# A change to a kernel

A Trainium2 kernel in Tile for eight cores. Each change is traced through the code before it is run; then its result is given, and at the end why.

## The inputs

From the reference program:

~~~python
D_MODEL = 1024
BATCH = 1
SEQ = 2048
DEPTH = 1
D_MIX = D_MODEL
D_CONV = D_MIX // 2
D_REC = D_MIX - D_CONV
CONV_WIDTH = 31
REC_EXPAND = 128
REC_HEADS = D_REC // REC_EXPAND
REC_DK = REC_EXPAND
REC_DV = D_REC // REC_HEADS
CHUNK = 64
D_IN = 2 * D_CONV + 4 * D_REC
IN_SPLITS = (D_CONV, 2 * D_CONV, 2 * D_CONV + D_REC, 2 * D_CONV + 2 * D_REC, 2 * D_CONV + 3 * D_REC)
N_GROUPS = 4
EXPERTS_PER_GROUP = 8
N_EXPERTS = N_GROUPS * EXPERTS_PER_GROUP
TOP_K = 2
D_EXPERT = D_MODEL // 4
EXPERT_BLOCK = 128
EPS = 1e-6
kernel_name = "hybrid_conv_hgrn2_hmoe_adaln"
_drawn_inputs = setup_float32
def setup_float32(seed: int = 0) -> dict:
    key = jax.random.key(0)
    ks = jax.random.split(key, 24)
    nrm = jax.random.normal
    f32 = jnp.float32
    L, D = DEPTH, D_MODEL
    return {
        "x": nrm(ks[0], (BATCH, SEQ, D), f32),
        "c": nrm(ks[1], (BATCH, D), f32),
        "w_ada": nrm(ks[2], (L, D, 6 * D), f32) * (0.5 * D ** -0.5),
        "b_ada": nrm(ks[3], (L, 6 * D), f32) * 0.01,
        "g_pre_mix": 1.0 + 0.01 * nrm(ks[4], (L, D), f32),
        "g_post_mix": 1.0 + 0.01 * nrm(ks[5], (L, D), f32),
        "w_in": nrm(ks[6], (L, D, D_IN), f32) * D ** -0.5,
        "dw_kernel": nrm(ks[7], (L, CONV_WIDTH, D_CONV), f32) * CONV_WIDTH ** -0.5,
        "dw_bias": nrm(ks[8], (L, D_CONV), f32) * 0.01,
        "conv_ln_gain": 1.0 + 0.01 * nrm(ks[9], (L, D_CONV), f32),
        "conv_ln_bias": nrm(ks[10], (L, D_CONV), f32) * 0.01,
        "lb_logits": nrm(ks[11], (L + 1, D_REC), f32) * 0.1,
        "rec_norm_gain": 1.0 + 0.01 * nrm(ks[12], (L, REC_DV), f32),
        "w_out": nrm(ks[13], (L, D_MIX, D), f32) * D_MIX ** -0.5,
        "g_pre_ffn": 1.0 + 0.01 * nrm(ks[14], (L, D), f32),
        "g_post_ffn": 1.0 + 0.01 * nrm(ks[15], (L, D), f32),
        "w_router_group": nrm(ks[16], (L, D, N_GROUPS), f32) * D ** -0.5,
        "b_router_group": nrm(ks[17], (L, N_GROUPS), f32) * 0.01,
        "w_router_expert": nrm(ks[18], (L, D, N_EXPERTS), f32) * D ** -0.5,
        "b_router_expert": nrm(ks[19], (L, N_EXPERTS), f32) * 0.01,
        "w_gate": nrm(ks[20], (L, N_EXPERTS, D, D_EXPERT), f32) * D ** -0.5,
        "w_up": nrm(ks[21], (L, N_EXPERTS, D, D_EXPERT), f32) * D ** -0.5,
        "w_down": nrm(ks[22], (L, N_EXPERTS, D_EXPERT, D), f32) * D_EXPERT ** -0.5,
    }
def setup_float32(seed=0):
    import zlib
    import numpy as np
    out = dict(_drawn_inputs(seed))
    spreads = {}
    factors = {'g_post_mix': 3.306,
     'dw_bias': 2.996,
     'conv_ln_gain': 3.862,
     'conv_ln_bias': 3.623,
     'lb_logits': 3.434,
     'rec_norm_gain': 3.389,
     'g_post_ffn': 8.0,
     'b_router_expert': 2.958}
    for name, (base, spread) in spreads.items():
        noise = np.random.default_rng([zlib.crc32(name.encode()), seed]).standard_normal(out[name].shape)
        drawn = base * np.exp(spread * noise) if base else spread * noise
        out[name] = __import__('jax').numpy.asarray(drawn.astype(out[name].dtype))
    for name, factor in factors.items():
        out[name] = (out[name] * factor).astype(out[name].dtype)
    return out
def setup_inputs():
    return {k: jnp.asarray(v).astype(jnp.bfloat16) for k, v in setup_float32(0).items()}
~~~

## The kernel

This version passes the check below. Parts that the changes do not touch are left out, as marked.

~~~python
import numpy as np
from contextlib import ExitStack
import concourse.bass as bass
from concourse.libnrt import PhysicalAddress, logical_to_physical_core_id
from concourse.replica_groups import get_dma_mask_from_physical
from concourse.kernels.custom_comms.operand import DstId, remote_transfer
from concourse import mybir
A = mybir.AluOpType
AF = mybir.ActivationFunctionType
AX = mybir.AxisListType
ET = mybir.EngineType
f32, f32r, f16, bf, i32, u32 = (
    mybir.dt.float32, mybir.dt.float32r, mybir.dt.float16,
    mybir.dt.bfloat16, mybir.dt.int32, mybir.dt.uint32,
)
G8 = [list(range(8))]
NB = 19
NBU = 9
EPS = 1e-6
DBG = None
def input_shard_spec():
    c = ("core_a", "core_b", "hbm")
    return {"w_ada": (None, None, c), "b_ada": (None, c)}
def kernel(tc, ins, outs):
    nc = tc.nc
    V, S, PE, GP, SY = nc.vector, nc.scalar, nc.tensor, nc.gpsimd, nc.sync
    def dbg(name, ap, dt=f32):
        if DBG is not None:
            DBG(nc, name, ap, dt)
# ... lines 30 to 49 left out
    pid = nc.sync.partition_id()
    with ExitStack() as es:
        cp = es.enter_context(tc.sbuf_pool(name="cp", bufs=1))
        dp = es.enter_context(tc.tile_pool(name="dp", bufs=1, space=bass.MemoryType.DRAM))
        psA = es.enter_context(tc.psum_pool(name="psA", bufs=4))
        psB = es.enter_context(tc.psum_pool(name="psB", bufs=4))
        def pA(shape=(128, 512), dt=f32):
            return psA.tile(list(shape), dt, name="pa")
        def pB(shape=(128, 512), dt=f32):
            return psB.tile(list(shape), dt, name="pb")
        S.preload_act_table_set("natural_log_exp_and_others")
        ct_ = cp.tile([128, const_np.shape[1]], f32, name="const_t")
        core = cp.tile([128, 24], f32, name="core_t")
        W = cp.tile([128, 6, 8, 512], bf, name="W")
        hall = dp.tile([2, 8, 128, 1024], bf, name="hall")
        Z = nc.dram_tensor("Zret", [2048, 1024], bf)
        Rb = [dp.tile([8, 128, 1024], bf, name=f"Rb{a}") for a in range(2)]
        rowd = dp.tile([4096], f32, name="rowd")
        u_d = [dp.tile([2, 128, 592], f16, name=f"u_d{i}") for i in range(2)]
        rowc = cp.tile([8, 128], bf, name="rowc")
        rowa = cp.tile([22, 128], bf, name="rowa")
        rowt = cp.tile([37, 128], bf, name="rowt")
        def flat(n):
            src = ins[n]
            return src[tuple(slice(None) for _ in src.shape)].flatten().rearrange("(k p) -> k p", p=128)
        rp_ = es.enter_context(tc.sbuf_pool(name="rp_", bufs=1))
        mx = es.enter_context(ExitStack())
        mp = mx.enter_context(tc.sbuf_pool(name="mp", bufs=1))
        p1s = ExitStack()
        xo = mp.tile([128, 2, 1024], bf, name="xo")
        p1 = p1s.enter_context(tc.sbuf_pool(name="p1", bufs=1))
        wada = p1.tile([128, 8, 768], bf, name="wada")
        xh = p1.tile([32, 1024], bf, name="xh")
        SY.dma_start(out=rowc[:], in_=flat("c"))
        SY.dma_start(out=xh[:], in_=ins["x"][0, bass.ds(((pid + 7) % 8) * 256 + 224, 32), :])
        SY.dma_start(out=xo[:], in_=ins["x"][0, bass.ds(pid * 256, 256), :].rearrange("(a p) c -> p a c", p=128))
        S.dma_start(out=ct_[:], in_=const_d[:, :])
# ... lines 87 to 89 left out
        S.dma_start(out=rowa[0:6, :], in_=flat("b_ada"))
        S.dma_start(out=rowa[6:14, :], in_=flat("g_pre_mix"))
        S.dma_start(out=rowa[14:22, :], in_=flat("lb_logits"))
        wi_src = ins["w_in"][0].rearrange("(k p) n -> p k n", p=128)
        def load_w(eng, sl):
            i = (3, 4, 0, 1, 2, 5)[sl]
            eng.dma_start(out=W[:, sl], in_=wi_src[:, :, i * 512:(i + 1) * 512])
        load_w(SY, 0)
        SY.dma_start(out=core[:], in_=core_d[bass.ds(pid, 1), :].partition_broadcast(128))
        wF, wI, wCV, wCG, wQ, wG = (W[:, i] for i in range(6))
        dwr = p1.tile([8, 4, 512], bf, name="dwr")
        V.memset(dwr[:], 0.0)
        GP.dma_start(out=dwr[0:7], in_=ins["dw_kernel"][0, 0:28, :].rearrange("(g j) c -> g j c", j=4))
        GP.dma_start(out=dwr[7:8, 0:3], in_=ins["dw_kernel"][0, 28:31, :].rearrange("(g j) c -> g j c", j=3))
# ... lines 104 to 109 left out
        wr = cp.tile([128, 8, 36], bf, name="wr")
        brow = cp.tile([128, 36], bf, name="brow")
        GP.dma_start(out=wr[:, :, 0:4], in_=ins["w_router_group"][0].rearrange("(k p) n -> p k n", p=128))
        GP.dma_start(out=wr[:, :, 4:36], in_=ins["w_router_expert"][0].rearrange("(k p) n -> p k n", p=128))
        GP.dma_start(out=brow[:, 0:4], in_=ins["b_router_group"][0:1, :].partition_broadcast(128))
        GP.dma_start(out=brow[:, 4:36], in_=ins["b_router_expert"][0:1, :].partition_broadcast(128))
        ident, causal, upper, iota = (ct_[:, i * 128:(i + 1) * 128] for i in range(4))
        tokid, reset16, tlc, repm = ct_[:, 512:528], ct_[:, 528:592], ct_[:, 592:594], ct_[:, 594:626]
        ident_b = cp.tile([128, 128], bf, name="ident_b")
        V.tensor_copy(ident_b[:], ident)
        eps_t = cp.tile([128, 1], f32, name="eps_t")
        V.memset(eps_t[:], EPS)
        ones_r = cp.tile([128, 2, 128], f32r, name="ones_r")
        ones_f = cp.tile([128, 2, 128], f32, name="ones_f")
        V.memset(ones_f[:, 0, :], 1.0 / 512.0)
        V.memset(ones_f[:, 1, :], 1.0 / 128.0)
        V.tensor_copy(ones_r[:], ones_f[:])
        def rstd_of(out, in_, scale):
            S.activation(out, in_, AF.Ln, bias=eps_t[:, 0:1], scale=scale)
            S.activation(out, out, AF.Exp, scale=-0.5)
        def sigmoid(out, in_, scale=-1.0, bias=0.0):
            S.activation(out, in_, AF.Exp, scale=scale, bias=bias)
            S.activation(out, out, AF.Ln, bias=1.0)
            S.activation(out, out, AF.Exp, scale=-1.0)
        mods = cp.tile([128, 8, 6], f32, name="mods")
        x2 = cp.tile([128, 2, 1024], f32, name="x2")
        W32 = cp.tile([128, 2, 4, 8], f32, name="W32")
        sel32 = cp.tile([128, 2, 4, 8], f32, name="sel32")
        cps_ = pA([128, 8], bf)
        PE.transpose(cps_[:], rowc[:], ident_b[0:8, 0:8])
        cv_ = p1.tile([128, 8], f32, name="cv_")
        V.tensor_copy(cv_[:], cps_[:])
        cnd = p1.tile([128, 8], f32, name="cnd")
        sigmoid(cnd[:], cv_[:])
        V.tensor_mul(cnd[:], cnd[:], cv_[:])
        chl = p1.tile([128, 8, 2], f16, name="chl")
# ... lines 146 to 153 left out
        vec = cp.tile([128, 2, 37], f32, name="vec")
        V.tensor_copy(vec[:, 0, 0:22], va_ps[:])
        def vc(n, k):
            j, o_ = off[n]
            return vec[:, j, o_:o_ + k]
        mo_l = p1.tile([128, 6], f32, name="mo_l")
        V.tensor_add(mo_l[:], mo_ps[:, :, 0], vc("b_ada", 6))
        V.tensor_add(mo_l[:], mo_l[:], mo_ps[:, :, 1])
        def gate_w(sl):
            V.tensor_copy(W[0:1, sl, 0, 0:1], mods[0:1, 0, 0:1])
# ... lines 164 to 169 left out
        ss = mp.tile([128, 3], f32, name="ss")
        junk = p1.tile([128, 1024], bf, name="junk")
# ... lines 172 to 176 left out
        xnT = p1.tile([128, 8, 288], f32, name="xnT")
        xn = [p1.tile([128, 1024], f32, name=f"xn{a}") for a in range(2)]
        xnh = p1.tile([32, 1024], f32, name="xnh")
# ... lines 180 to 189 left out
        a1 = mp.tile([128, 8], f32, name="a1")
        V.scalar_tensor_tensor(a1[:], mf[:, 8:16], 1.0, vc("g_pre_mix", 8), A.add, A.mult)
        hT = mp.tile([128, 2, 8, 288], f16, name="hT")
# ... lines 193 to 195 left out
        for k in range(8):
            V.tensor_sub(hT[:, 1, k, :], xnT[:, k, :], hT[:, 0, k, :])
        def proj(out, w, c0, halo=False):
            for j in range(2):
                for k in range(8):
                    PE.matmul(out, w[:, k, c0:c0 + 128], hT[:, j, k, (0 if halo else 32):288],
                              start=(k == 0 and j == 0), stop=(k == 7 and j == 1))
        dwr2 = p1.tile([8, 16, 4, 32], bf, name="dwr2")
# ... lines 204 to 207 left out
        dwc = mp.tile([128, 16, 8], f32, name="dwc")
        S.copy(dwc[:], dw_ps[:])
        wst = mp.tile([128, 16, 8, 32], bf, name="wst")
        lbv = mp.tile([128, 4], f32, name="lbv")
        oml = mp.tile([128, 4], f32, name="oml")
        noml = mp.tile([128, 4], f32, name="noml")
# ... lines 214 to 218 left out
        msk = mp.tile([128, 512], f32, name="msk")
# ... lines 220 to 222 left out
        p2 = mx.enter_context(tc.sbuf_pool(name="p2", bufs=1))
        tw = mx.enter_context(tc.sbuf_pool(name="tw", bufs=2))
        def big(nm, dt=f32, tag=None):
            return p2.tile([128, 4, 256], dt, name=nm, tag=tag or nm)
        def two(t, j):
            return t[:, 2 * j:2 * j + 2, :].rearrange("p h c -> p (h c)")
        def ch(ap):
            return ap.rearrange("p (n c) -> p n c", c=64)
        eb, ki, ke = big("eb"), big("ki"), big("ke")
        aL = mp.tile([128, 4, 4], f32, name="aL")
        for hp in range(2):
# ... lines 234 to 236 left out
            e1 = tw.tile([128, 512], f32, name="e1")
            sigmoid(e1[:], pf[:])
            lf = tw.tile([128, 512], f32, name="lf")
            kk_ = two(ki, hp)
            for j in range(2):
                h = 2 * hp + j
                sl = slice(j * 256, (j + 1) * 256)
                S.activation(lf[:, sl], e1[:, sl], AF.Ln, scale=oml[:, h:h + 1], bias=lbv[:, h:h + 1])
                V.tensor_scalar(kk_[:, sl], e1[:, sl], noml[:, h:h + 1], oml[:, h:h + 1], A.mult, A.add)
            bt = tw.tile([128, 512], f32, name="bt")
            V.tensor_tensor_scan(bt[:], msk[:], lf[:], 0.0, A.mult, A.add)
            ebp = two(eb, hp)
            S.activation(ebp, bt[:], AF.Exp)
            S.activation(bt[:], bt[:], AF.Exp, scale=-1.0)
            V.tensor_mul(kk_, kk_, bt[:])
            V.tensor_copy(aL[:, 2 * hp:2 * hp + 2, :].rearrange("p h n -> p (h n)"), ch(ebp)[:, :, 63])
            V.tensor_mul(ch(two(ke, hp)), ch(kk_), ch(ebp)[:, :, 63:64].to_broadcast([128, 8, 64]))
        vv = p2.tile([128, 2, 512], f32, name="vv")
        for a in range(2):
            pi = pA()
            for j in range(2):
                for k in range(8):
                    PE.matmul(pi[:], hT[:, j, k, 32 + a * 128:160 + a * 128], wI[:, k, :],
                              start=(k == 0 and j == 0), stop=(k == 7 and j == 1))
            S.copy(vv[:, a, :], pi[:])
        wo_src = ins["w_out"][0].rearrange("(k p) n -> p k n", p=128)
        for i in range(2):
            SY.dma_start(out=W[:, i], in_=wo_src[:, :, i * 512:(i + 1) * 512])
        wo = [W[:, 0], W[:, 1]]
        for t in range(16):
            GP.tensor_mul(wst[:, t], dwc[:, t].unsqueeze(2).to_broadcast([128, 8, 32]),
                          repm.unsqueeze(1).to_broadcast([128, 8, 32]))
        u = mp.tile([128, 4, 2, 296], f16, name="u")
        V.memset(u[:, :, :, 288:296], 0.0)
        urep = [p2.tile([128, 8, 588], f16, name=f"urep{i}") for i in range(2)]
        def conv_in(T):
            pg, pv = pA(), pA()
            proj(pg[:, 0:288], wCG, T * 128, True)
            proj(pv[:, 0:288], wCV, T * 128, True)
            e = tw.tile([128, 512], f32, name="e1")
            sigmoid(e[:, 0:288], pg[:, 0:288])
            V.tensor_mul(e[:, 0:288], pv[:, 0:288], e[:, 0:288])
            V.tensor_scalar_mul(e[:, 0:32], e[:, 0:32], core[:, 0:1])
            V.tensor_copy(u[:, T, 0, 0:288], e[:, 0:288])
            V.tensor_sub(u[:, T, 1, 0:288], e[:, 0:288], u[:, T, 0, 0:288])
            if T % 2:
                i = T // 2
                SY.dma_start(out=u_d[i][:].rearrange("t p s -> p t s"), in_=u[:, T - 1:T + 1].rearrange("p t h s -> p t (h s)"))
                for j in range(4):
                    SY.dma_start(out=urep[i][32 * j:32 * j + 32], in_=u_d[i][:].rearrange("t (q c) s -> c (t q) s", q=4)[:, :, j:j + 588])
        cA = mp.tile([128, 4, 5], f32, name="cA")
        cAx = mp.tile([128, 2, 8], f32, name="cAx")
        keT = p2.tile([128, 2, 4, 128], f32, name="keT")
        L = [p2.tile([128, 4, 128], f32, name=f"L{n}") for n in range(3)]
        pay = p2.tile([128, 516], f32, name="pay")
        L.append(pay[:, 0:512].rearrange("p (h e) -> p h e", h=4))
        def states():
# ... lines 294 to 298 left out
            for a in range(2):
                tp = pB()
                for h in range(4):
                    PE.transpose(tp[:, h * 128:(h + 1) * 128], ke[:, h, a * 128:(a + 1) * 128], ident)
                S.copy(keT[:, a, :, :].rearrange("p h d -> p (h d)"), tp[:])
            for n in range(4):
                cps = pB()
                a, r0 = n // 2, (n % 2) * 64
                for h in range(4):
                    PE.matmul(cps[:, h * 128:(h + 1) * 128], keT[r0:r0 + 64, a, h, :], vv[r0:r0 + 64, a, h * 128:(h + 1) * 128],
                              start=True, stop=True)
                cv = cps[:].rearrange("p (h e) -> p h e", h=4)
                if n == 0:
                    S.copy(L[0][:], cv)
                else:
                    for h in range(4):
                        V.scalar_tensor_tensor(L[n][:, h, :], L[n - 1][:, h, :], aL[:, h, n:n + 1], cv[:, h, :], A.mult, A.add)
        conv_in(0)
        states()
        evs = p2.tile([128, 8, 516], f32, name="evs")
        with tc.collective(replica_groups=G8, shared_outs=[evs[:]], sems=1) as cc:
            inc = cc.remote_dma_broadcast_einops(evs[:], pay[:], remote_sem=cc.sems[0], repeat="R p c -> S p R c")
            cc.wait_inc(cc.sems[0], inc, acquire=[evs[:]])
        vt_ps = pB([128, 37], bf)
        PE.transpose(vt_ps[:], rowt[:], ident_b[0:37, 0:37])
        V.tensor_copy(vec[:, 1, :], vt_ps[:])
        cols = cp.tile([128, 4, 8], f32, name="cols")
        V.tensor_mul(cols[:, 0, :], mf[:, 16:24], vc("g_post_mix", 8))
        V.scalar_tensor_tensor(cols[:, 1, :], mf[:, 32:40], 1.0, vc("g_pre_ffn", 8), A.add, A.mult)
        V.tensor_copy(cols[:, 2, :], mf[:, 24:32])
        V.tensor_mul(cols[:, 3, :], mf[:, 40:48], vc("g_post_ffn", 8))
        rp = pB([32, 128])
        PE.transpose(rp[:], cols[:].rearrange("p a k -> p (a k)"), ident)
        rs = mp.tile([32, 128], f32, name="rs")
        V.tensor_copy(rs[:], rp[:])
        SY.dma_start(out=rowd[:].rearrange("(k p) -> k p", p=128), in_=rs[:])
        def rowbc(pool, i, **kw):
            t = pool.tile([128, 1024], f32, name=f"rowb{i}", **kw)
            SY.dma_start(out=t[:], in_=rowd[i * 1024:(i + 1) * 1024].unsqueeze(0).partition_broadcast(128))
            return t
        for T in range(1, 4):
            conv_in(T)
        qd = big("qd")
        for hp in range(2):
            pq = pA()
            for j in range(2):
                proj(pq[:, j * 256:(j + 1) * 256], wQ, (2 * hp + j) * 128)
            e1 = tw.tile([128, 512], f32, name="e1")
            sigmoid(e1[:], pq[:])
            V.tensor_mul(e1[:], pq[:], e1[:])
            V.tensor_mul(two(qd, hp), e1[:], two(eb, hp))
        gs = big("gs")
        for hp in range(2):
            pg = pA()
            for j in range(2):
                proj(pg[:, j * 256:(j + 1) * 256], wG, (2 * hp + j) * 128)
            e1 = tw.tile([128, 512], f32, name="e1")
            sigmoid(e1[:], pg[:])
            V.scalar_tensor_tensor(two(gs, hp), pg[:], vc("rec_norm_gain", 1), e1[:], A.mult, A.mult)
        for g in range(4):
            for nm, o0 in (("w_gate", 0), ("w_up", 256)):
                SY.dma_start(out=W[:, 2 + g, :, o0:o0 + 256],
                             in_=ins[nm][0, bass.ds(pid + 8 * g, 1), :, :].rearrange("o (k p) n -> p (o k) n", p=128))
        v = big("v")
        vr = big("vr", f32r)
        sq = big("sq", f32r)
        for T in range(4):
            cps = pA()
            for g in range(8):
                for hl in range(2):
                    for q in range(4):
                        c0 = hl * 296 + 2 + 4 * g
                        PE.matmul(cps[32 * q:32 * q + 32, 0:256], wst[:, 4 * T + q, g, :],
                                  urep[T // 2][:, (T % 2) * 4 + q, c0:c0 + 256],
                                  start=(g == 0 and hl == 0), stop=(g == 7 and hl == 1),
                                  tile_position=(0, 32 * q), skip_group_check=True)
            db = vc("dw_bias", 4)[:, T:T + 1]
            S.activation(v[:, T, :], cps[:, 0:256], AF.Identity, bias=db)
            S.activation(sq[:, T, :], cps[:, 0:256], AF.Square, bias=db)
            V.tensor_scalar_add(vr[:, T, :], cps[:, 0:256], db)
        yT = mp.tile([128, 2, 8, 256], f16, name="yT")
        st = pB()
        for T in range(4):
            PE.matmul(st[:, 0:256], ones_r[:, 0, :], vr[:, T, :], start=(T == 0), stop=(T == 3), skip_group_check=True)
        for T in range(4):
            PE.matmul(st[:, 256:512], ones_r[:, 0, :], sq[:, T, :], start=False, stop=(T == 3), skip_group_check=True)
        mean = p2.tile([128, 256], f32, name="mean")
        var = p2.tile([128, 256], f32, name="var")
        V.tensor_copy(mean[:], st[:, 0:256])
        V.tensor_mul(var[:], mean[:], mean[:])
        V.tensor_sub(var[:], st[:, 256:512], var[:])
        V.tensor_scalar_max(var[:], var[:], 0.0)
        rstd_of(var[:], var[:], 1.0)
        yc = big("yc", tag="sq")
        for T in range(4):
            (GP if T % 2 else V).tensor_sub(v[:, T, :], v[:, T, :], mean[:])
        for j in range(2):
            for T in (2 * j, 2 * j + 1):
                V.tensor_mul(v[:, T, :], v[:, T, :], var[:])
                V.tensor_scalar(v[:, T, :], v[:, T, :], vc("conv_ln_gain", 4)[:, T:T + 1], vc("conv_ln_bias", 4)[:, T:T + 1], A.mult, A.add)
            sigmoid(two(yc, j), two(v, j))
            V.tensor_mul(two(v, j), two(v, j), two(yc, j))
            yh = yT[:, 0, 2 * j:2 * j + 2, :].rearrange("p h c -> p (h c)")
            S.copy(yh, two(v, j))
            GP.tensor_sub(yT[:, 1, 2 * j:2 * j + 2, :].rearrange("p h c -> p (h c)"), two(v, j), yh)
        Am = p2.tile([128, 2, 4, 128], f32, name="Am", tag="keT")
        for a in range(2):
            sp = pA()
            for h in range(4):
                PE.matmul(sp[:, h * 128:(h + 1) * 128], ki[:, h, a * 128:(a + 1) * 128], qd[:, h, a * 128:(a + 1) * 128],
                          start=True, stop=True)
            V.tensor_mul(Am[:, a, :, :], sp[:].rearrange("p (h c) -> p h c", h=4),
                         causal.unsqueeze(1).to_broadcast([128, 4, 128]))
        qd2 = big("qd2", tag="ke")
        for hp in range(2):
            GP.tensor_mul(ch(two(qd2, hp)), ch(two(qd, hp)),
                          cAx[:, hp].unsqueeze(2).to_broadcast([128, 8, 64]))
        Am_ = mp.tile([128, 8, 4], f32, name="Am_")
        V.tensor_mul(Am_[:], evs[:, :, 512:516], core[:, 1:9].unsqueeze(2).to_broadcast([128, 8, 4]))
        V.tensor_add(Am_[:], Am_[:], core[:, 9:17].unsqueeze(2).to_broadcast([128, 8, 4]))
        cf = mp.tile([128, 8, 4], f32, name="cf")
        V.memset(cf[:, 6, :], 1.0)
        for r in range(5, -1, -1):
            V.tensor_mul(cf[:, r, :], cf[:, r + 1, :], Am_[:, r + 1, :])
        V.tensor_mul(cf[:, 0:7], cf[:, 0:7], core[:, 1:8].unsqueeze(2).to_broadcast([128, 7, 4]))
        Sf = p2.tile([128, 4, 128], f32, name="Sf")
        for h in range(4):
            V.tensor_scalar_mul(Sf[:, h, :], evs[:, 0, h * 128:(h + 1) * 128], cf[:, 0, h:h + 1])
            for r in range(1, 7):
                V.scalar_tensor_tensor(Sf[:, h, :], evs[:, r, h * 128:(h + 1) * 128], cf[:, r, h:h + 1], Sf[:, h, :], A.mult, A.add)
        po = [pB(), pB()]
        for h in range(4):
            ob = po[h // 2][:, (h % 2) * 256:(h % 2) * 256 + 256]
            for a in range(2):
                PE.matmul(ob[:, a * 128:(a + 1) * 128], vv[:, a, h * 128:(h + 1) * 128], Am[:, a, h, :],
                          start=(h % 2 == 0 and a == 0), stop=False, skip_group_check=True)
            for n in range(1, 4):
                PE.matmul(ob[:, n * 64:(n + 1) * 64], L[n - 1][:, h, :], qd[:, h, n * 64:(n + 1) * 64],
                          start=False, stop=False, skip_group_check=True)
            PE.matmul(ob, Sf[:, h, :], qd2[:, h, :], start=False, stop=True, skip_group_check=True)
        rows = [rowbc(p2, 0, tag="eb"), rowbc(p2, 1, tag="qd"), rowbc(p2, 2, tag="vv")]
        zt = mp.tile([128, 256], bf, name="zt")
        V.tensor_scalar(zt[:], mean[:], 0.0, 0.0, A.max, A.min)
        for a in range(8):
            SY.dma_start(out=Z[a * 256:(a + 1) * 256, :].rearrange("(p a) (k c) -> p (a k) c", p=128, c=256), in_=zt[:].unsqueeze(1).to_broadcast([128, 8, 256]))
        osq = big("osq", f32r, tag="vr")
        orr = big("orr", tag="ki")
        for j in range(2):
            S.activation(two(osq, j), po[j][:], AF.Square)
            rp = pA()
            PE.matmul(rp[:], ones_r[:, 1, :], two(osq, j), start=True, stop=True)
            rstd_of(two(orr, j), rp[:], 1.0)
        for j in range(2):
            ov = two(orr, j)
            V.tensor_mul(ov, ov, po[j][:])
            V.tensor_mul(ov, ov, two(gs, j))
            yh = yT[:, 0, 4 + 2 * j:6 + 2 * j, :].rearrange("p h c -> p (h c)")
            S.copy(yh, ov)
            V.tensor_sub(yT[:, 1, 4 + 2 * j:6 + 2 * j, :].rearrange("p h c -> p (h c)"), ov, yh)
        h2b = cp.tile([128, 2, 1024], bf, name="h2b")
        st2 = cp.tile([128, 2, 4], f32, name="st2")
        lgt = cp.tile([128, 2, 36], f32, name="lgt")
        wra = mp.tile([128, 8, 36], f32, name="wra")
        wrf = mp.tile([128, 8, 36], f32, name="wrf")
        GP.tensor_copy(wrf[:], wr[:])
        GP.tensor_mul(wra[:], wrf[:], cols[:, 1, :].unsqueeze(2).to_broadcast([128, 8, 36]))
        cb = cp.tile([128, 36], f32, name="cb")
        cbp = pA([128, 36])
        for k in range(8):
            PE.matmul(cbp[:], cols[:, 2, k:k + 1].to_broadcast([128, 128]), wrf[:, k, :], start=(k == 0), stop=(k == 7))
        V.tensor_add(cb[:], cbp[:], brow[:])
        py = [[pB(), pB()], [pB(), pB()]]
        def wout(a, ks, first, last):
            for i in range(2):
                for k in ks:
                    for j in range(2):
                        PE.matmul(py[a][i][:], yT[:, j, k, a * 128:(a + 1) * 128], wo[i][:, k, :],
                                  start=(first and k == ks[0] and j == 0), stop=(last and k == ks[-1] and j == 1))
        junk2 = p2.tile([128, 1024], bf, name="junk2", tag="L0")
        def post(a):
            for i in range(2):
                S.activation(junk2[:, 0:512], py[a][i][:], AF.Square, accum_out=st2[:, a, i:i + 1])
            V.tensor_add(st2[:, a, 2:3], st2[:, a, 0:1], st2[:, a, 1:2])
            rstd_of(st2[:, a, 2:3], st2[:, a, 2:3], 1.0 / 1024.0)
            for i in range(2):
                sl = slice(i * 512, (i + 1) * 512)
                V.scalar_tensor_tensor(x2[:, a, sl], py[a][i][:], st2[:, a, 2:3], rows[0][:, sl], A.mult, A.mult)
                V.tensor_add(x2[:, a, sl], x2[:, a, sl], xo[:, a, sl])
            S.activation(junk2[:], x2[:, a, :], AF.Square, accum_out=st2[:, a, 3:4])
            rstd_of(st2[:, a, 3:4], st2[:, a, 3:4], 1.0 / 1024.0)
        def router(a):
            xT = p2.tile([128, 8, 128], f32, name=f"x2T{a}", tag=("ke", "gs")[a])
            for j in range(2):
                tp = pA()
                for k in range(4):
                    PE.transpose(tp[:, k * 128:(k + 1) * 128], x2[:, a, (4 * j + k) * 128:(4 * j + k + 1) * 128], ident)
                (S.copy if j else V.tensor_copy)(xT[:, 4 * j:4 * j + 4, :].rearrange("p k t -> p (k t)"), tp[:])
            lp = pA([128, 36])
            for k in range(8):
                PE.matmul(lp[:], xT[:, k, :], wra[:, k, :], start=(k == 0), stop=(k == 7))
            V.scalar_tensor_tensor(lgt[:, a, :], lp[:], st2[:, a, 3:4], cb[:], A.mult, A.add)
        def h2(a):
            h2t = p2.tile([128, 1024], f32, name="h2t", tag="ki")
            GP.tensor_mul(h2t[:], x2[:, a, :], rows[1][:])
            V.scalar_tensor_tensor(h2b[:, a, :], h2t[:], st2[:, a, 3:4], rows[2][:], A.mult, A.add)
        wout(0, list(range(8)), True, True)
        post(0)
        wout(1, list(range(8)), True, True)
        ep = None
        def t_(shape, nm, dt=f32):
            return rp_.tile(list(shape), dt, name=nm)
        Mr = t_([128, 8, 8], "Mr")
        with tc.collective(replica_groups=G8, shared_outs=[hall[0], hall[1], Mr[:]], sems=3) as cc:
            h2(0)
            inc0 = cc.remote_dma_broadcast_einops(hall[0], h2b[:, 0, :], remote_sem=cc.sems[0], repeat="R p c -> S R p c")
# ... lines 514 to 517 left out
            gm = t_([128, 2], "gm")
            V.tensor_reduce(gm[:], gl, AX.X, A.max)
            ge = t_([128, 2, 4], "ge")
            V.tensor_sub(ge[:], gl, gm[:].unsqueeze(2).to_broadcast([128, 2, 4]))
            gsel = t_([128, 2, 4], "gsel")
            V.tensor_single_scalar(gsel[:], ge[:], 0.0, A.is_ge)
            S.activation(ge[:], ge[:], AF.Exp)
            gp = t_([128, 2], "gp")
            V.tensor_reduce(gp[:], ge[:], AX.X, A.add)
            V.tensor_scalar(gsel[:], gsel[:], 2e30, -1e30, A.mult, A.add)
            el = t_([128, 2, 4, 8], "el")
            V.tensor_tensor(el[:], lgt[:, :, 4:36].rearrange("p a (g e) -> p a g e", g=4),
                            gsel[:].unsqueeze(3).to_broadcast([128, 2, 4, 8]), A.min)
            e3 = el[:].rearrange("p a g e -> p a (g e)")
            m1 = t_([128, 2, 2], "m1")
            V.tensor_reduce(m1[:, :, 0], e3, AX.X, A.max)
            d1 = t_([128, 2, 32], "d1")
            V.tensor_sub(d1[:], e3, m1[:, :, 0:1].to_broadcast([128, 2, 32]))
            d2 = t_([128, 2, 32], "d2")
            V.tensor_single_scalar(d2[:], d1[:], 0.0, A.is_ge)
            V.scalar_tensor_tensor(d2[:], d2[:], -2e30, d1[:], A.mult, A.add)
            V.tensor_reduce(m1[:, :, 1], d2[:], AX.X, A.max)
            s3 = sel32[:].rearrange("p a g e -> p a (g e)")
            V.tensor_tensor(s3, d1[:], m1[:, :, 1:2].to_broadcast([128, 2, 32]), A.is_ge)
            S.activation(d1[:], d1[:], AF.Exp)
            den = t_([128, 2], "den")
# ... lines 544 to 547 left out
            w3 = W32[:].rearrange("p a g e -> p a (g e)")
            V.tensor_mul(d1[:], d1[:], den[:].unsqueeze(2).to_broadcast([128, 2, 32]))
            V.tensor_scalar_max(d1[:], d1[:], 1e-30)
            V.tensor_mul(w3, d1[:], s3)
# ... lines 552 to 565 left out
        def t_(shape, nm, dt=f32):
            return ep.tile(list(shape), dt, name=nm)
        wdn = W[:, 0:2].rearrange("p s k n -> p (s k n)").rearrange("p (e k n) -> p e k n", e=4, k=2)
        V.tensor_copy(W[0:1, 0, 0, 0:1], Mr[0:1, 0, 0:1])
        for g in range(4):
            SY.dma_start(out=wdn[:, g, :, :],
                         in_=ins["w_down"][0, bass.ds(pid + 8 * g, 1), :, :].rearrange("o (k p) n -> p (o k) n", p=128))
        row3 = rowbc(ep, 3)
        M = Mr[:].rearrange("p r (a g) -> p (r a) g", a=2)
        Mk = t_([128, 4, 16], "Mk")
        V.tensor_single_scalar(Mk[:].rearrange("p g t -> p t g"), M, 0.0, A.is_gt)
        rt = t_([128, 4], "rt")
        V.tensor_reduce(rt[:], Mk[:], AX.X, A.add)
        ones1 = t_([128, 128], "ones1")
        V.memset(ones1[:], 1.0)
        pp = pA([128, 8])
        PE.matmul(pp[:, 0:4], upper, rt[:], start=True, stop=True)
        PE.matmul(pp[:, 4:8], ones1[:], rt[:], start=True, stop=True)
        sc = t_([128, 4, 16], "sc")
        V.tensor_tensor_scan(sc[:].rearrange("p g t -> p (g t)"), reset16, Mk[:].rearrange("p g t -> p (g t)"), 0.0, A.mult, A.add)
        cnt = t_([128, 4, 16], "cnt")
        tb = t_([128, 16], "tb")
# ... lines 588 to 627 left out
        slot = t_([128, 2, NB], "slot")
# ... lines 629 to 645 left out
        def gather(b, st):
            st["xg"] = xgp.tile([128, 1024], bf, name="xg")
            GP.indirect_dma_start(out=st["xg"][:], out_offset=None, in_=hrows,
                                  in_offset=bass.IndirectOffsetOnAxis(ap=gidx[:, b:b + 1].bitcast(u32), axis=0))
        def stA(b, st):
            st["ev"] = nc.values_load(ebi[0:1, b:b + 1], engines=(ET.PE,), min_val=0, max_val=3)
            tp = pA([128, 8, 128], bf)
            for k in range(8):
                PE.transpose(tp[:, k, :], st["xg"][:, k * 128:(k + 1) * 128], ident_b[:])
            st["xgT"] = ew.tile([128, 8, 128], bf, name="xgT")
            V.tensor_copy(st["xgT"][:], tp[:])
        def stB(b, st):
            gu = pB()
            for k in range(8):
                PE.matmul(gu[:], st["xgT"][:, k, :], W[:, 2:6][:, bass.ds(st["ev"], 1), k, :].rearrange("p o n -> p (o n)"),
                          start=(k == 0), stop=(k == 7))
            eg = ew.tile([128, 256], f32, name="eg")
            sigmoid(eg[:], gu[:, 0:256])
            V.scalar_tensor_tensor(eg[:], gu[:, 0:256], slot[:, 1, b:b + 1], eg[:], A.mult, A.mult)
            st["hb"] = ew.tile([128, 256], bf, name="hb")
            V.tensor_mul(st["hb"][:], gu[:, 256:512], eg[:])
        def stC(b, st):
            tp2 = pA([128, 2, 128], bf)
            for k in range(2):
                PE.transpose(tp2[:, k, :], st["hb"][:, k * 128:(k + 1) * 128], ident_b[:])
            st["hbT"] = ew.tile([128, 2, 128], bf, name="hbT")
            V.tensor_copy(st["hbT"][:], tp2[:])
        def stD(b, st):
            yb = ew.tile([128, 1024], bf, name="yb")
            for i in range(2):
                yp = pB()
                for k in range(2):
                    PE.matmul(yp[:], st["hbT"][:, k, :], wdn[:, bass.ds(st["ev"], 1), k, i * 512:(i + 1) * 512].rearrange("p o n -> p (o n)"),
                              start=(k == 0), stop=(k == 1))
                S.copy(yb[:, i * 512:(i + 1) * 512], yp[:])
            w = GP.indirect_dma_start(out=Z[:, :], out_offset=bass.IndirectOffsetOnAxis(ap=sidx[:, b:b + 1].bitcast(u32), axis=0),
                                      in_=yb[:], in_offset=None, bounds_check=2047, oob_is_err=False)
            for o in scat:
                tc.declare_no_dep(w.ins, o.ins, reason="the blocks' rows are distinct")
            if b < NBU:
                scat.append(w)
        xgp = es.enter_context(tc.sbuf_pool(name="xgp", bufs=8))
        def run(bs):
            sts = [dict() for _ in bs]
            for b, st in zip(bs, sts):
                gather(b, st)
            n = len(bs)
            for s_ in range(-1, n + 2):
                for d, f in ((1, stA), (0, stB), (-1, stC), (-2, stD)):
                    if 0 <= s_ + d < n:
                        f(bs[s_ + d], sts[s_ + d])
        run(list(range(NBU)))
        with tc.If(nbv > NBU):
            run([NBU, NBU + 1])
        with tc.If(nbv > NBU + 2):
            run(list(range(NBU + 2, NB)))
        s8 = t_([128, 2, 8], "s8")
        V.tensor_reduce(s8[:], sel32[:].rearrange("p a g e -> p a e g"), AX.X, A.add)
        c8 = t_([128, 2, 8], "c8")
        cc_f = t_([128, 2, 2], "ccf")
        V.tensor_mul(c8[:], s8[:], iota[:, 0:8].unsqueeze(1).to_broadcast([128, 2, 8]))
        V.tensor_reduce(cc_f[:, 0, :], c8[:], AX.X, A.max)
        rev = t_([128, 8], "rev")
        V.tensor_scalar(rev[:], iota[:, 0:8], -1.0, 7.0, A.mult, A.add)
        V.tensor_mul(c8[:], s8[:], rev[:].unsqueeze(1).to_broadcast([128, 2, 8]))
        V.tensor_reduce(cc_f[:, 1, :], c8[:], AX.X, A.max)
        V.tensor_scalar(cc_f[:, 1, :], cc_f[:, 1, :], -1.0, 7.0, A.mult, A.add)
        ci = t_([128, 2, 2], "ci", i32)
        V.scalar_tensor_tensor(ci[:], cc_f[:], 128.0, tlc[:, 0:1].unsqueeze(1).to_broadcast([128, 2, 2]), A.mult, A.add)
        fin = t_([128, 2, 1024], "fin", bf)
        st3 = t_([128, 2], "st3")
        allf = [t_([128, 7, 1024], f"allf{a}", bf) for a in range(2)]
        def fetch(a):
            r_ = []
            for j in range(2):
                t = ew.tile([128, 1024], bf, name=f"rg{j}")
                GP.indirect_dma_start(out=t[:], out_offset=None, in_=Rb[a][:].rearrange("r t c -> (r t) c"),
                                      in_offset=bass.IndirectOffsetOnAxis(ap=ci[:, j, a:a + 1].bitcast(u32), axis=0))
                r_.append(t)
            return r_
        def combine(a, r_):
            ysum = ew.tile([128, 1024], f32, name="ysum")
            V.tensor_add(ysum[:], r_[0][:], r_[1][:])
            jk = ew.tile([128, 1024], bf, name="jk")
            S.activation(jk[:], ysum[:], AF.Square, accum_out=st3[:, a:a + 1])
            V.tensor_mul(ysum[:], ysum[:], row3[:])
            rstd_of(st3[:, a:a + 1], st3[:, a:a + 1], 1.0 / 1024.0)
            V.scalar_tensor_tensor(fin[:, a, :], ysum[:], st3[:, a:a + 1], x2[:, a, :], A.mult, A.add)
        def to_rank0(cc, a):
            for arm in tc.SwitchCoreId([ET.Pool], n=128):
                r = arm.logical % 8
                pa0 = PhysicalAddress.from_phys(logical_to_physical_core_id(arm.logical - r, 0))
                if r:
                    mask = get_dma_mask_from_physical(arm.pa.phys, pa0.phys)
                    cc.remote_dma_fused([remote_transfer(
                        dst_ids=[DstId(rid=pa0.rid, pnc=pa0.pnc)], dma_engine_mask=mask,
                        remote_sem=cc.sems[2 + a].sem, src=fin[:, a, :], dst=allf[a][:, r - 1, :])])
                else:
                    tot = 0
                    for q in range(1, 8):
                        paq = PhysicalAddress.from_phys(logical_to_physical_core_id(arm.logical + q, 0))
                        tot += get_dma_mask_from_physical(paq.phys, pa0.phys).bit_count()
                    cc.wait_inc(cc.sems[2 + a], tot, acquire=[allf[a][:]])
        cidi = t_([128, 1], "cidi", i32)
        V.tensor_copy(cidi[:], core[:, 0:1])
        cid = nc.values_load(cidi[0:1, 0:1], min_val=0, max_val=1)
        ov_ = outs[0][0].rearrange("(r a p) c -> p r a c", a=2, p=128)
        with tc.collective(replica_groups=G8, shared_outs=[Rb[0][:], Rb[1][:], allf[0][:], allf[1][:]], sems=4) as cc:
            incs = [cc.remote_dma_broadcast_einops(Rb[a][:], Z[a * 1024:(a + 1) * 1024, :], remote_sem=cc.sems[a],
                                                   rearrange="R (S t) c -> S R t c") for a in range(2)]
            got = []
            for a in range(2):
                cc.wait_inc(cc.sems[a], incs[a], acquire=[Rb[a][:]])
                got.append(fetch(a))
            for a in range(2):
                combine(a, got[a])
                to_rank0(cc, a)
        with tc.If(cid < 1):
            for a in range(2):
                SY.dma_start(out=ov_[:, 0, a, :], in_=fin[:, a, :])
                SY.dma_start(out=ov_[:, 1:8, a, :], in_=allf[a][:])
~~~

## The check

Each version is built for the chip and then run in the instruction-level simulator with its race detector on. The run must end, and the outputs must be finite and agree with the reference within bounds. A version can fail by a data race, a semaphore race, a deadlock, NaN or inf, wrong values, a read of memory that it has not written, or a refusal by the build. The simulator fills memory that was never written with NaN and refuses most reads of bytes that still belong to an earlier tile. Tile gives a tile its slot at its first write; tiles of one tag take their slots in the order in which the code first writes them, while other ready work may be reordered; a deadlock over slots is found when the kernel is built.

## Change 1, to the kernel above

~~~diff
--- before.py
+++ after.py
@@ -327,6 +327,16 @@
         V.scalar_tensor_tensor(cols[:, 1, :], mf[:, 32:40], 1.0, vc("g_pre_ffn", 8), A.add, A.mult)
         V.tensor_copy(cols[:, 2, :], mf[:, 24:32])
         V.tensor_mul(cols[:, 3, :], mf[:, 40:48], vc("g_post_ffn", 8))
+        colh = mp.tile([128, 2, 8], f16, name="colh")
+        V.tensor_copy(colh[:, 0, :], cols[:, 2, :])
+        V.tensor_sub(colh[:, 1, :], cols[:, 2, :], colh[:, 0, :])
+        cb = cp.tile([128, 36], f32, name="cb")
+        cbp = pB([128, 36])
+        for k in range(8):
+            for j in range(2):
+                PE.matmul(cbp[:], colh[:, j, k:k + 1].to_broadcast([128, 128]), wr[:, k, :],
+                          start=(k == 0 and j == 0), stop=(k == 7 and j == 1))
+        V.tensor_add(cb[:], cbp[:], brow[:])
         rp = pB([32, 128])
         PE.transpose(rp[:], cols[:].rearrange("p a k -> p (a k)"), ident)
         rs = mp.tile([32, 128], f32, name="rs")
@@ -347,60 +357,6 @@
             sigmoid(e1[:], pq[:])
             V.tensor_mul(e1[:], pq[:], e1[:])
             V.tensor_mul(two(qd, hp), e1[:], two(eb, hp))
-        gs = big("gs")
-        for hp in range(2):
-            pg = pA()
-            for j in range(2):
-                proj(pg[:, j * 256:(j + 1) * 256], wG, (2 * hp + j) * 128)
-            e1 = tw.tile([128, 512], f32, name="e1")
-            sigmoid(e1[:], pg[:])
-            V.scalar_tensor_tensor(two(gs, hp), pg[:], vc("rec_norm_gain", 1), e1[:], A.mult, A.mult)
-        for g in range(4):
-            for nm, o0 in (("w_gate", 0), ("w_up", 256)):
-                SY.dma_start(out=W[:, 2 + g, :, o0:o0 + 256],
-                             in_=ins[nm][0, bass.ds(pid + 8 * g, 1), :, :].rearrange("o (k p) n -> p (o k) n", p=128))
-        v = big("v")
-        vr = big("vr", f32r)
-        sq = big("sq", f32r)
-        for T in range(4):
-            cps = pA()
-            for g in range(8):
-                for hl in range(2):
-                    for q in range(4):
-                        c0 = hl * 296 + 2 + 4 * g
-                        PE.matmul(cps[32 * q:32 * q + 32, 0:256], wst[:, 4 * T + q, g, :],
-                                  urep[T // 2][:, (T % 2) * 4 + q, c0:c0 + 256],
-                                  start=(g == 0 and hl == 0), stop=(g == 7 and hl == 1),
-                                  tile_position=(0, 32 * q), skip_group_check=True)
-            db = vc("dw_bias", 4)[:, T:T + 1]
-            S.activation(v[:, T, :], cps[:, 0:256], AF.Identity, bias=db)
-            S.activation(sq[:, T, :], cps[:, 0:256], AF.Square, bias=db)
-            V.tensor_scalar_add(vr[:, T, :], cps[:, 0:256], db)
-        yT = mp.tile([128, 2, 8, 256], f16, name="yT")
-        st = pB()
-        for T in range(4):
-            PE.matmul(st[:, 0:256], ones_r[:, 0, :], vr[:, T, :], start=(T == 0), stop=(T == 3), skip_group_check=True)
-        for T in range(4):
-            PE.matmul(st[:, 256:512], ones_r[:, 0, :], sq[:, T, :], start=False, stop=(T == 3), skip_group_check=True)
-        mean = p2.tile([128, 256], f32, name="mean")
-        var = p2.tile([128, 256], f32, name="var")
-        V.tensor_copy(mean[:], st[:, 0:256])
-        V.tensor_mul(var[:], mean[:], mean[:])
-        V.tensor_sub(var[:], st[:, 256:512], var[:])
-        V.tensor_scalar_max(var[:], var[:], 0.0)
-        rstd_of(var[:], var[:], 1.0)
-        yc = big("yc", tag="sq")
-        for T in range(4):
-            (GP if T % 2 else V).tensor_sub(v[:, T, :], v[:, T, :], mean[:])
-        for j in range(2):
-            for T in (2 * j, 2 * j + 1):
-                V.tensor_mul(v[:, T, :], v[:, T, :], var[:])
-                V.tensor_scalar(v[:, T, :], v[:, T, :], vc("conv_ln_gain", 4)[:, T:T + 1], vc("conv_ln_bias", 4)[:, T:T + 1], A.mult, A.add)
-            sigmoid(two(yc, j), two(v, j))
-            V.tensor_mul(two(v, j), two(v, j), two(yc, j))
-            yh = yT[:, 0, 2 * j:2 * j + 2, :].rearrange("p h c -> p (h c)")
-            S.copy(yh, two(v, j))
-            GP.tensor_sub(yT[:, 1, 2 * j:2 * j + 2, :].rearrange("p h c -> p (h c)"), two(v, j), yh)
         Am = p2.tile([128, 2, 4, 128], f32, name="Am", tag="keT")
         for a in range(2):
             sp = pA()
@@ -436,18 +392,72 @@
                 PE.matmul(ob[:, n * 64:(n + 1) * 64], L[n - 1][:, h, :], qd[:, h, n * 64:(n + 1) * 64],
                           start=False, stop=False, skip_group_check=True)
             PE.matmul(ob, Sf[:, h, :], qd2[:, h, :], start=False, stop=True, skip_group_check=True)
-        rows = [rowbc(p2, 0, tag="eb"), rowbc(p2, 1, tag="qd"), rowbc(p2, 2, tag="vv")]
-        zt = mp.tile([128, 256], bf, name="zt")
-        V.tensor_scalar(zt[:], mean[:], 0.0, 0.0, A.max, A.min)
-        for a in range(8):
-            SY.dma_start(out=Z[a * 256:(a + 1) * 256, :].rearrange("(p a) (k c) -> p (a k) c", p=128, c=256), in_=zt[:].unsqueeze(1).to_broadcast([128, 8, 256]))
-        osq = big("osq", f32r, tag="vr")
+        v = big("v")
+        vr = big("vr", f32r)
+        sq = big("sq", f32r)
+        for T in range(4):
+            cps = pA()
+            for g in range(8):
+                for hl in range(2):
+                    for q in range(4):
+                        c0 = hl * 296 + 2 + 4 * g
+                        PE.matmul(cps[32 * q:32 * q + 32, 0:256], wst[:, 4 * T + q, g, :],
+                                  urep[T // 2][:, (T % 2) * 4 + q, c0:c0 + 256],
+                                  start=(g == 0 and hl == 0), stop=(g == 7 and hl == 1),
+                                  tile_position=(0, 32 * q), skip_group_check=True)
+            db = vc("dw_bias", 4)[:, T:T + 1]
+            S.activation(v[:, T, :], cps[:, 0:256], AF.Identity, bias=db)
+            S.activation(sq[:, T, :], cps[:, 0:256], AF.Square, bias=db)
+            V.tensor_scalar_add(vr[:, T, :], cps[:, 0:256], db)
+        gs = big("gs")
+        for hp in range(2):
+            pg = pA()
+            for j in range(2):
+                proj(pg[:, j * 256:(j + 1) * 256], wG, (2 * hp + j) * 128)
+            e1 = tw.tile([128, 512], f32, name="e1")
+            sigmoid(e1[:], pg[:])
+            V.scalar_tensor_tensor(two(gs, hp), pg[:], vc("rec_norm_gain", 1), e1[:], A.mult, A.mult)
+        for g in range(4):
+            for nm, o0 in (("w_gate", 0), ("w_up", 256)):
+                SY.dma_start(out=W[:, 2 + g, :, o0:o0 + 256],
+                             in_=ins[nm][0, bass.ds(pid + 8 * g, 1), :, :].rearrange("o (k p) n -> p (o k) n", p=128))
+        osq = big("osq", f32r, tag="eb")
         orr = big("orr", tag="ki")
         for j in range(2):
             S.activation(two(osq, j), po[j][:], AF.Square)
             rp = pA()
             PE.matmul(rp[:], ones_r[:, 1, :], two(osq, j), start=True, stop=True)
             rstd_of(two(orr, j), rp[:], 1.0)
+        yT = mp.tile([128, 2, 8, 256], f16, name="yT")
+        st = pA()
+        for T in range(4):
+            PE.matmul(st[:, 0:256], ones_r[:, 0, :], vr[:, T, :], start=(T == 0), stop=(T == 3), skip_group_check=True)
+        for T in range(4):
+            PE.matmul(st[:, 256:512], ones_r[:, 0, :], sq[:, T, :], start=False, stop=(T == 3), skip_group_check=True)
+        mean = p2.tile([128, 256], f32, name="mean")
+        var = p2.tile([128, 256], f32, name="var")
+        V.tensor_copy(mean[:], st[:, 0:256])
+        V.tensor_mul(var[:], mean[:], mean[:])
+        V.tensor_sub(var[:], st[:, 256:512], var[:])
+        V.tensor_scalar_max(var[:], var[:], 0.0)
+        rstd_of(var[:], var[:], 1.0)
+        yc = big("yc", tag="sq")
+        for T in range(4):
+            (GP if T % 2 else V).tensor_sub(v[:, T, :], v[:, T, :], mean[:])
+        for j in range(2):
+            for T in (2 * j, 2 * j + 1):
+                V.tensor_mul(v[:, T, :], v[:, T, :], var[:])
+                V.tensor_scalar(v[:, T, :], v[:, T, :], vc("conv_ln_gain", 4)[:, T:T + 1], vc("conv_ln_bias", 4)[:, T:T + 1], A.mult, A.add)
+            sigmoid(two(yc, j), two(v, j))
+            V.tensor_mul(two(v, j), two(v, j), two(yc, j))
+            yh = yT[:, 0, 2 * j:2 * j + 2, :].rearrange("p h c -> p (h c)")
+            S.copy(yh, two(v, j))
+            GP.tensor_sub(yT[:, 1, 2 * j:2 * j + 2, :].rearrange("p h c -> p (h c)"), two(v, j), yh)
+        rows = [rowbc(p2, 0, tag="eb"), rowbc(p2, 1, tag="qd"), rowbc(p2, 2, tag="vv")]
+        zt = mp.tile([128, 256], bf, name="zt")
+        V.tensor_scalar(zt[:], mean[:], 0.0, 0.0, A.max, A.min)
+        for a in range(8):
+            SY.dma_start(out=Z[a * 256:(a + 1) * 256, :].rearrange("(p a) (k c) -> p (a k) c", p=128, c=256), in_=zt[:].unsqueeze(1).to_broadcast([128, 8, 256]))
         for j in range(2):
             ov = two(orr, j)
             V.tensor_mul(ov, ov, po[j][:])
@@ -462,11 +472,6 @@
         wrf = mp.tile([128, 8, 36], f32, name="wrf")
         GP.tensor_copy(wrf[:], wr[:])
         GP.tensor_mul(wra[:], wrf[:], cols[:, 1, :].unsqueeze(2).to_broadcast([128, 8, 36]))
-        cb = cp.tile([128, 36], f32, name="cb")
-        cbp = pA([128, 36])
-        for k in range(8):
-            PE.matmul(cbp[:], cols[:, 2, k:k + 1].to_broadcast([128, 128]), wrf[:, k, :], start=(k == 0), stop=(k == 7))
-        V.tensor_add(cb[:], cbp[:], brow[:])
         py = [[pB(), pB()], [pB(), pB()]]
         def wout(a, ks, first, last):
             for i in range(2):
@@ -501,7 +506,8 @@
             h2t = p2.tile([128, 1024], f32, name="h2t", tag="ki")
             GP.tensor_mul(h2t[:], x2[:, a, :], rows[1][:])
             V.scalar_tensor_tensor(h2b[:, a, :], h2t[:], st2[:, a, 3:4], rows[2][:], A.mult, A.add)
-        wout(0, list(range(8)), True, True)
+        wout(0, list(range(4)), True, False)
+        wout(0, list(range(4, 8)), False, True)
         post(0)
         wout(1, list(range(8)), True, True)
         ep = None
@@ -759,8 +765,8 @@
                 got.append(fetch(a))
             for a in range(2):
                 combine(a, got[a])
+            for a in range(2):
                 to_rank0(cc, a)
-        with tc.If(cid < 1):
-            for a in range(2):
-                SY.dma_start(out=ov_[:, 0, a, :], in_=fin[:, a, :])
-                SY.dma_start(out=ov_[:, 1:8, a, :], in_=allf[a][:])
+                with tc.If(cid < 1):
+                    SY.dma_start(out=ov_[:, 0, a, :], in_=fin[:, a, :])
+                    SY.dma_start(out=ov_[:, 1:8, a, :], in_=allf[a][:])
~~~

### Trace

1. The diff in order.
 - Hunk 1: new `colh` (mp, f16, [128,2,8], 32 bytes a partition). `cb`/`cbp` move up, `cbp` from psA to psB, and the product is now `colh` times `wr` in 16 matmuls.
 - Hunk 2: the `gs` projection, `w_gate`/`w_up` loads, convolution, `yT`, `st`, `mean`/`var` and `yc` blocks leave their old place.
 - Hunk 3: they return after `po`, convolution before `gs`. `osq` changes tag from "vr" to "eb", `st` from psB to psA. `rows` and the zeroing of `Z` come after the layer norm.
 - Hunk 4: the old `cb` block goes.
 - Hunk 5: `wout(0, ...)` splits into k 0..3 and k 4..7.
 - Hunk 6: both `combine` calls come before both `to_rank0` calls, and `tc.If(cid < 1)` moves inside the collective, once per a.

2. `colh`: is each operand written before its read? `V.tensor_copy(cols[:, 2, :], mf[:, 24:32])` stands just above. `colh[:, 0]` is its f16 rounding and `colh[:, 1]` the residue. `wr` and `brow` were loaded by GP DMAs far above, under those names. The later reader of `cb` is `router`, so the name exists in time. Every one of the bytes has a writer.

3. Is an f16 stationary operand against a bf16 moving one legal, and is the sum right? `wout` already multiplies f16 `yT` (stationary) by bf16 `wo` (moving), and the printed kernel builds. The broadcast to [128,128] with step 0 had the same form on `cols`. Trips: k=0,j=0 has start; k=3,j=1 neither; k=7,j=1 stop. This is 16 matmuls in one group of 36 columns, in one bank. High plus residue keeps about 22 bits; `wr` is exact in bf16, as `wrf` was. The value equals the old one up to rounding of order 1e-7, so routing is not visibly moved.

4. psB order is now: transposes and `cps` in `states`, `vt_ps`, `cbp`, `rp` [32,128], `po[0]`, `po[1]`, then four `py`. There are four slots. `cbp` is released by `V.tensor_add(cb...)`, `rp` by the copy to `rs`. `po` then holds two slots until `V.tensor_mul(ov, ov, po[j][:])`. Does anything between take a psB slot that only a later step frees? `st` was the psB tile there and is now pA; `cps`, `pg`, `rp` are pA. `py[0][0]` and `py[0][1]` get the two free slots, `py[1]` those of `po`. The `po` readers need `orr`, which does not need `py`. No cycle forms over psB.

5. psA: `sp` twice, `cps` four times, `pg` twice, `rp` twice, `st` once, then the router's. Each is freed by S or V readers whose other inputs are already produced: `cps` by three reads into `v`, `sq`, `vr`; `pg` by sigmoid and the `gs` write; `rp` by `rstd_of`; `st` by `mean` and the `var` subtraction. `st` is allocated after the second `rp`, and nothing before it waits on it. This leaves no slot deadlock.

6. `st` bits: the T=0 matmul into 0:256 has start=True. By the Trainium skill's page on PSUM this clears the written-bits of the whole bank for the quadrants written, so the first sq matmul at 256:512 with start=False overwrites and T=1..3 add. An intervening order of sq before vr would be harmful: does the move invite it? Both sets of inputs are now finished before `gs` and `osq` work, so the vr matmul is ready no later than the sq one in code order. The bank assignment alone changed.

7. SBUF tags of one buffer.
 - "eb": `eb`, `osq`, `rowb0`. The last printed readers of `eb` are `ke`, `aL`, and `two(qd, hp)`, all ahead of `osq`. `osq` is read by the `rp` matmuls, then `rowb0` is loaded. First writes follow code order; all are 4096 bytes.
 - "ki": `ki` is last read by the `sp` matmuls, then `orr`, then `h2t`.
 - "sq": `yc` after the `st` matmuls.
 - "qd", "vv": read by the `po` matmuls and `qd2` before the `rows` DMAs.
 - "ke": `qd2`, then `x2T0`; "gs": `gs`, then `x2T1`.
 
 Could `states` (partly left out) read `eb` later? It is called before `po`, so the order holds either way.

8. The weight loads overwrite `W[:, 2..5]`, which are `wCV`, `wCG`, `wQ`, `wG`. The last reader is now the `gs` projection, printed immediately above the loads; `wCV`/`wCG` finish in `conv_in(3)`. The SY queue may then hold these loads, the two of g=3 (over `wG`) waiting on `gs`, ahead of the `rows` DMAs. Does `gs` need `rows`? It needs `hT`, `wG`, `vec` only, so SY delays but does not lock.

9. `po` before the convolution can make PE wait for `evs`. Does that arrival depend on later PE work of any core? Each peer sends `pay` after `states()`, which precedes. It does not.

10. `zt` reads `mean`, written a few lines above it now; max 0 then min 0 gives zeros. The eight `Z` writes still precede every scatter in program order.

11. `wout(0, 0..3, True, False)`: for i=0, start at k=0,j=0, no stop; the same for i=1. The second call: no start; stop at k=7,j=1 per i. Two groups are open at once, but `py[0][0]` and `py[0][1]` are separate banks, so neither start clears the other's bits. `post(0)` reads after the stop. `yT[:, :, 0:4]` comes from the convolution, 4..7 from the `ov` loop.

12. The tail, rank 0: combine 0, combine 1, Pool waits sems[2] for `tot`, If 0 stores `fin[:,0]` and `allf[0]`, Pool waits sems[3], If 1. Peers: send a=0, skip, send a=1, skip. Does a peer's a=1 send wait on rank 0's If? No instruction printed makes it so; as data, the sends need only `fin[:, 1]`, finished earlier. No hang.

13. Are the SY reads of `allf[a]` ordered after arrival, now that the collective's exit no longer intervenes? `cc.wait_inc(cc.sems[2 + a], tot, acquire=[allf[a][:]])` makes the acquire the access that SY's DMA depends on. The same form, with `Rb[a]`, already precedes `fetch(a)` inside this collective. Here the wait sits in a Pool arm, a difference; but the `allf` readers in the unchanged version also relied on that arm's acquire. `cid` is loaded for all engines before the block. The two parts of `allf` are separate tiles, so later a=1 arrivals do not touch `allf[0]` while it is stored. Nothing printed forbids an If in a collective, and the Trainium skill does not say.

14. Weighing: no fault was followed to a failure. The riskiest access is SY's read of `allf[a]` inside the collective, closed by the `acquire=[allf[a][:]]` line; next is the "eb" reuse by `osq`, closed by `two(qd, hp)` being the last `eb` reader earlier in order. The forecast is a pass, with the remaining doubt on the If within the collective.

Verdict before the run: it passes the check (chance of passing: 77 in 100).

### Result

The version passed the check.

## Why change 1 passed

A near version deadlocked:

~~~text
concourse.bass_interp.DeadlockException: Deadlock detected!
Tile osq_1339 (needed by I-1341, InstActivation from kernel.py::427) is waiting for a slot of tag 'vr' of pool 'p2' (bufs=1); all of that tag's slots are held by vr_980.
If the tiles on a line above must be live at the same time, raise bufs= for their tag or give some of them another tag.
Core 0, ins I-1343, InstMatmult from kernel.py::429 deadlocked waiting for instruction I-1341, InstActivation from kernel.py::427 to complete in instruction I-1343
Core 0, ins I-1344, InstActivation from kernel.py::128 deadlocked waiting for instruction I-1343, InstMatmult from kernel.py::429 to complete in instruction I-1344
[cut]
~~~

From that version to this one:

~~~diff
--- before.py
+++ after.py
@@ -422,5 +422,5 @@
                 SY.dma_start(out=W[:, 2 + g, :, o0:o0 + 256],
                              in_=ins[nm][0, bass.ds(pid + 8 * g, 1), :, :].rearrange("o (k p) n -> p (o k) n", p=128))
-        osq = big("osq", f32r, tag="vr")
+        osq = big("osq", f32r, tag="eb")
         orr = big("orr", tag="ki")
         for j in range(2):
~~~

The move puts the `osq` loop ahead of the `st` matmuls that read `vr`, so the slot `osq` takes is the weak place. The line that keeps it right is `osq = big("osq", f32r, tag="eb")`. The printed readers of `eb`, ending with `V.tensor_mul(two(qd, hp), e1[:], two(eb, hp))`, are written before it, and the next tile of that tag, `rowb0`, comes after the `rp` matmuls that read `osq`.

In the near version the tag was "vr". The message says `osq_1339`, needed by the activation I-1341, waits for the one slot of 'vr', held by `vr_980`, and that I-1343, a matmul, waits for I-1341. `vr` is given up only after its last reader, `PE.matmul(st[:, 0:256], ones_r[:, 0, :], vr[:, T, :], ...)`, which the change writes after the `rp` matmul. The message is cut before naming the `st` matmuls, but the code closes the ring: `rp` and `st` both come from `pA()`, so they share one tag and `st` is first written after `rp`, whose first write is the matmul I-1343 that reads `osq`. The rule comes from the message: with bufs=1, a tile waits until the earlier holder of its tag is released.

In the earlier passing kernel the tag "vr" was safe because the `st` matmuls stood well above `osq`.

On a chip. No chip run of this version is shown, and a pass in the simulator leaves that open.

The trace in hindsight. Step 7 decided it: the `eb` readers end before `osq`, and `rowb0` follows it. It did not say why "vr" had become unusable.

Step 6 is false in "The bank assignment alone changed": the `st` matmuls also moved behind the `rp` matmuls of the `osq` loop, the order that, with `osq` in the tag "vr", hung the near version. Its "the vr matmul is ready no later than the sq one" is a guess, since V writes `vr` and S writes `sq`, but the order does not rest on it: two TensorE instructions that write one bank of one tile get queue order, as written.

Step 12 is false in "Pool waits sems[2] for `tot`" and the same for sems[3]: `cc.wait_inc` there only declares the count and holds no engine; the later reads of `allf[a]` wait.

Step 13 repeats this in "Here the wait sits in a Pool arm": the `wait_inc` itself executes nothing in the arm, and the store of `allf[a]` in the If, which comes after the arms join, waits for the largest count that any arm announced.

Step 13 also left the If inside the collective open; the pass settles that for the build and simulator.

To carry over. When a block is moved ahead of another, check for each tile in it that shares a bufs=1 tag whether the last reader of the tag's earlier tile is still written before the new tile's first write.
